# A change to a kernel

A Trainium2 kernel in raw Bass. Each change is traced through the code before it is run; then its result is given, and at the end why.

## The inputs

From the reference program:

~~~python
D_MODEL = 1024
BATCH = 1
SEQ = 512
DEPTH = 2
CHUNK = 64
N_MIXERS = 4
HEAD_DIM = 64
ROT_DIM = HEAD_DIM // 4
ROPE_THETA = 500000.0
NORM_EPS = 1e-6
QBLK = 128
NEG_INF = -1e30
A_HEADS = D_MODEL // HEAD_DIM
A_KV_HEADS = 4
WINDOW = 128
WIN_CHUNKS = WINDOW // CHUNK
B_HEADS = D_MODEL // (2 * HEAD_DIM)
C_HEADS = D_MODEL // HEAD_DIM
C_LOOKBACK = 8
MAX_REL = 256
D_HEADS = D_MODEL // HEAD_DIM
D_KV_HEADS = 4
IDX_HEADS = 8
IDX_DIM = 64
TOPK_MAX = 256
D_FF = 2816
CONV_W = 3
A_IN = (A_HEADS + 2 * A_KV_HEADS) * HEAD_DIM
B_IN = 3 * B_HEADS * 2 * HEAD_DIM
C_IN = 3 * C_HEADS * HEAD_DIM
D_IN = (D_HEADS + 2 * D_KV_HEADS) * HEAD_DIM + IDX_HEADS * IDX_DIM + IDX_DIM + IDX_HEADS
kernel_name = 'hybrid_chunk_causal_interleaved_trunk'
_drawn_inputs = setup_inputs
def setup_inputs(seed: int = 0) -> dict:
    key = jax.random.key(seed)
    ks = iter(jax.random.split(key, 32))
    f32 = jnp.float32
    def w(shape, fan_in):
        return jax.random.normal(next(ks), shape, f32) * fan_in ** -0.5
    def gain(shape):
        return 1.0 + 0.02 * jax.random.normal(next(ks), shape, f32)
    def small(shape, sc):
        return sc * jax.random.normal(next(ks), shape, f32)
    na, nb, nc, nd = (_n_layers_of(i) for i in range(N_MIXERS))
    x = jax.random.normal(next(ks), (BATCH, SEQ, D_MODEL), f32)
    offset = jax.random.randint(next(ks), (BATCH, 1), 0, 4096, dtype=jnp.int32)
    positions = (offset + jnp.arange(SEQ, dtype=jnp.int32)[None, :]).astype(jnp.int32)
    return {
        'x': x,
        'positions': positions,
        'attn_norm': gain((DEPTH, D_MODEL)),
        'ffn_norm': gain((DEPTH, D_MODEL)),
        'ffn_w_up': w((DEPTH, D_MODEL, 2 * D_FF), D_MODEL),
        'ffn_conv_w': w((DEPTH, CONV_W, D_FF), CONV_W),
        'ffn_conv_b': small((DEPTH, D_FF), 0.02),
        'ffn_w_down': w((DEPTH, D_FF, D_MODEL), D_FF),
        'a_w_in': w((na, D_MODEL, A_IN), D_MODEL),
        'a_sinks': small((na, A_HEADS), 0.5),
        'a_w_out': w((na, A_HEADS * HEAD_DIM, D_MODEL), A_HEADS * HEAD_DIM),
        'b_w_in': w((nb, D_MODEL, B_IN), D_MODEL),
        'b_lam_q1': small((nb, HEAD_DIM), 0.1),
        'b_lam_k1': small((nb, HEAD_DIM), 0.1),
        'b_lam_q2': small((nb, HEAD_DIM), 0.1),
        'b_lam_k2': small((nb, HEAD_DIM), 0.1),
        'b_subln': gain((nb, 2 * HEAD_DIM)),
        'b_w_out': w((nb, B_HEADS * 2 * HEAD_DIM, D_MODEL), B_HEADS * 2 * HEAD_DIM),
        'c_w_in': w((nc, D_MODEL, C_IN), D_MODEL),
        'c_rel_bias': small((nc, C_HEADS, 2 * MAX_REL + 1), 0.1),
        'c_w_out': w((nc, C_HEADS * HEAD_DIM, D_MODEL), C_HEADS * HEAD_DIM),
        'd_w_in': w((nd, D_MODEL, D_IN), D_MODEL),
        'd_idx_knorm': gain((nd, IDX_DIM)),
        'd_w_out': w((nd, D_HEADS * HEAD_DIM, D_MODEL), D_HEADS * HEAD_DIM),
        'final_norm': gain((D_MODEL,)),
    }
def setup_inputs(seed=0):
    import zlib
    import numpy as np
    out = dict(_drawn_inputs(seed))
    spreads = {}
    factors = {'attn_norm': 2.726,
     'ffn_conv_b': 3.625,
     'a_sinks': 64.0,
     'b_lam_q2': 190.151,
     'b_subln': 49.122,
     'final_norm': 23.215}
    for name, (base, spread) in spreads.items():
        noise = np.random.default_rng([zlib.crc32(name.encode()), seed]).standard_normal(out[name].shape)
        drawn = base * np.exp(spread * noise) if base else spread * noise
        out[name] = __import__('jax').numpy.asarray(drawn.astype(out[name].dtype))
    for name, factor in factors.items():
        out[name] = (out[name] * factor).astype(out[name].dtype)
    return out
~~~

## The kernel

This version passes the check below. Parts that the changes do not touch are left out, as marked.

~~~python
from contextlib import ExitStack
from itertools import chain
import math
import concourse.bass as bass
from concourse import mybir
P = 128
T = 512
NT = T // P
D = 1024
KC = D // P
HD = 64
UW = 384
F = 2816
FB = F // P
# ... lines 15 to 24 left out
UA, UB = 4, 8
# ... lines 26 to 32 left out
for _name, _n, _cols, _dmas, _cut in (
        ("attnA", UA, KC * UW, 3, 4), ("outA", OB, None, 1, 4),
        ("up0", FB, KC * 2 * P, 2, 1), ("down0", FB, D, 1, 2),
        ("attnB", UB, KC * UW, 3, 4), ("outB", OB, None, 1, 4),
        ("up1", FB, KC * 2 * P, 2, 1), ("down1", FB, D, 1, 2)):
# ... lines 38 to 42 left out
R_CONVW, R_CONVB, R_ATTN, R_FFN, R_SUBLN, R_ALL = 0, 66, 88, 96, 104, 105
# ... lines 44 to 67 left out
def trunk(nc, x, positions, attn_norm, ffn_norm, ffn_w_up, ffn_conv_w, ffn_conv_b, ffn_w_down,
# ... lines 69 to 71 left out
    with ctx:
# ... lines 73 to 84 left out
        h_hi = sb("h_hi", [P, KC, T], F32R)
        h_lo = sb("h_lo", [P, KC, T], F32R)
        w_hi = sb("w_hi", [P, 2, KC * UW], F32R)
        w_lo = sb("w_lo", [P, 2, KC * UW], F32R)
        xT = sb("xT", [P, KC, T])
        raw = sb("raw", [P, 2, KC * UW])
        htmp = sb("htmp", [P, 2, T])
        sq = sb("sq", [P, 2, T])
        rstd = sb("rstd", [P, T])
        vecs = sb("vecs", [P, 240])
        vecT = vecs[:, 0:2 * R_ALL].rearrange("p (l r) -> p l r", l=2)
# ... lines 96 to 102 left out
        ropeB = sq[:, 1, 0:NT * 6 * ROT].rearrange("p (t h d) -> p t h d", t=NT, h=6)
# ... lines 104 to 125 left out
        with ExitStack() as st:
            u_all = sb("u_all", [P, FB, T], F32, st)
# ... lines 128 to 135 left out
            x_tok = sb("x_tok", [P, NT, D], F32, st)
            grow = sb("grow", [KC, P], F32, st)
            vrow = sb("vrow", [P, 2, P], F32, st)
            pos_i = sb("pos_i", [NT, P], I32, st)
            pos_f = sb("pos_f", [NT, P], F32, st)
            posT = sb("posT", [P, NT], F32, st)
            x_ss = sb("x_ss", [P, NT], F32, st)
            invf = sb("invf", [P, HALF], F32, st)
            ang = sb("ang", [P, NT, HALF], F32, st)
            turns = sb("turns", [P, NT, HALF], F32, st)
            angneg = sb("angneg", [P, NT, HALF], F32, st)
            lam = sb("lam", [P, 4, HD], F32, st)
            sink_in = sb("sink_in", [P, UA * 4], F32, st)
            angcos = sb("angcos", [P, NT, HALF], F32, st)
        ps = ctx.enter_context(nc.psum_tensor("ps", [P, 8, T], F32))
        PJ, TB, OBK = (0, 1), 6, 7
# ... lines 152 to 157 stand in the diff
        vec_landed = sem("vec_landed")
        sink_landed = sem("sink_landed")
        lam_landed = sem("lam_landed")
        pos_landed = sem("pos_landed")
        raw_landed = [sem("raw_landed0"), sem("raw_landed1")]
        hi_done = sem("hi_done")
        lo_done = sem("lo_done")
        const_done = sem("const_done")
        kz_done = sem("kz_done")
        ident_done = sem("ident_done")
        pos_done = sem("pos_done")
        posT_tr = sem("posT_tr")
        posT_done = sem("posT_done")
        ang_done = sem("ang_done")
        trig_done = sem("trig_done")
        vecT_tr = sem("vecT_tr")
# ... lines 174 to 182 left out
        x_ready = sem("x_ready")
        sq_done = sem("sq_done")
# ... lines 185 to 188 left out
        hhi_done = sem("hhi_done")
        hlo_done = sem("hlo_done")
# ... lines 191 to 220 left out
        u_done = sem("u_done")
# ... lines 222 to 224 left out
        down_done = sem("down_done")
# ... lines 226 to 235 left out
        def first_x(kc, t=None):
# ... lines 237 to 245 left out
        def values(kind, dst, s, t, bank):
            src = ps[:, bank, 2 * P:UW]
# ... lines 248 to 299 left out
        NORM = {"A": 0, "F0": 1, "B": 2, "F1": 3}
# ... lines 301 to 308 left out
        def wait_used(eng, ph, i):
# ... lines 310 to 312 left out
            elif ph[:3] == "out":
                eng.wait_ge(oproj_done, KC * l + sum(OUT_BLOCKS[i]))
            elif ph[:2] == "up":
                eng.wait_ge(up_done, i + (FB * l + 1))
            elif isinstance(i, int) and i == FB - 1:
                eng.wait_ge(down_done, KC * (l + 1))
            else:
                eng.wait_ge(down_used, i + ((FB - 1) * l + 1))
        @block.sync
        def _(sp):
# ... lines 323 to 335 left out
            def load(ph, s, turn, wait):
# ... lines 337 to 339 left out
                elif wait == "before":
# ... lines 341 to 344 left out
                elif ph[:3] == "out":
# ... lines 346 to 351 left out
                elif ph[:2] == "up":
# ... lines 353 to 363 left out
            def vectors(l):
                n = CONVW * FB
                sp.dma_start(vrow[R_CONVW:R_CONVW + n, l, :],
                             ffn_conv_w[l].rearrange("c (f p) -> (c f) p", p=P)).then_inc(vec_landed, 16)
                sp.dma_start(vrow[R_CONVB:R_CONVB + FB, l, :],
                             ffn_conv_b[l].rearrange("(f p) -> f p", p=P)).then_inc(vec_landed, 16)
                sp.dma_start(vrow[R_ATTN:R_ATTN + KC, l, :],
# ... lines 371 to 430 left out
        def _(pe):
            def hi_lo(out_, a_hi, a_lo, b_hi, b_lo, start, stop):
                pe.matmul(out_, a_lo, b_hi, start=start, stop=False)
                pe.matmul(out_, a_hi, b_lo, start=False, stop=False)
                return pe.matmul(out_, a_hi, b_hi, start=False, stop=stop)
# ... lines 436 to 456 left out
                             ident[0:R_ALL, 0:R_ALL]).then_inc(vecT_tr, 1)
            def mean_square(norm):
                pe.wait_ge(ss_done, KC * norm)
                pe.matmul(ps[:, TB, :], ones_d, ssacc[:, :], start=True, stop=True)\
                  .then_inc(ms_done, 1)
            def mean_square_tok(norm):
                pe.wait_ge(ss_done, KC * norm)
                for t in range(NT):
                    ins = pe.matmul(ps[:, OBK, t:t + 1], ssacc[:, t * P:(t + 1) * P], ones_d[:, 0:1],
                                    start=True, stop=True)
                ins.then_inc(ms_done, 1)
            def projection(kind, u, s, tiles):
                ph = PHASE[kind]
                wh = w_hi[:, s, :].rearrange("p (k n) -> p k n", k=KC)
                wl = w_lo[:, s, :].rearrange("p (k n) -> p k n", k=KC)
                tile0 = NT * (u + UNIT0[kind])
# ... lines 473 to 481 stand in the diff
                        unit1 = isinstance(u, int) and u == 1 and t < 2
                        pe.wait_ge(vlo_done, tile0 + (t - NT + 1 if unit1 else t - 1))
# ... lines 484 to 495 stand in the diff
            def first_pair():
                wh = w_hi[:, 0, :].rearrange("p (k n) -> p k n", k=KC)
                wl = w_lo[:, 0, :].rearrange("p (k n) -> p k n", k=KC)
                pe.wait_ge(posT_done, 2)
                for kc in range(KC):
                    if kc % 2 == 0:
                        pe.wait_ge(lo_done, part_done("attnA", 0, kc // 2))
                    pe.wait_ge(hlo_done0, kc + 1)
                    for t in range(2):
                        tok = slice(t * P, (t + 1) * P)
                        ins = hi_lo(ps[:, t, 0:UW], h_hi[:, kc, tok], h_lo[:, kc, tok],
                                    wh[:, kc, :], wl[:, kc, :], start=(kc == 0), stop=(kc == KC - 1))
                        if kc == KC - 1:
                            ins.then_inc(proj_done, 1)
                    if kc >= FIRST_BACK:
                        for t in range(2, NT):
# ... lines 512 to 522 left out
            def transposes(bank, blocks, inputs):
                for (c, i) in zip(blocks, inputs):
                    ins = pe.transpose(ps[:, bank, c * P:(c + 1) * P], i, ident[:, :])
                return ins
            def fill_qk(kind, u, c):
# ... lines 528 to 534 left out
                elif not (isinstance(u, int) and u == 0):
# ... lines 536 to 538 left out
            def start_unit0(kind):
# ... lines 540 to 546 left out
                if kind == "B":
                    mean_square_tok(NORM["B"])
# ... lines 549 to 569 left out
            def scores_a(u, t):
# ... lines 571 to 575 left out
                    pe.wait_ge(plo_done, tile_no("A", u, t - 2))
                for j in range(2):
                    g, bank = 2 * t + j, s_bank(t) + j
                    masked = t == 0 and j == 0
                    for m, (a, b) in enumerate(((qt_lo, kz_hi), (qt_hi, kz_lo), (qt_hi, kz_hi))):
                        ins = pe.matmul(ps[:, bank, 0:2 * P], head_queries(a)[:, g, :, :], keys_of(b, t, j),
                                        start=(m == 0), stop=(m == 2 and not masked))
                    if masked:
                        out_ = ps[:, bank, 0:2 * P].rearrange("p (e k) -> p e k", e=2)[:, :, HD:P]
# ... lines 585 to 588 left out
                pe.wait_ge(p_done, tile_no("A", u, t))
                transposes(s_bank(t), (0, 2, 1, 3), [prob_a[:, t % 2, k * P:(k + 1) * P] for k in range(4)])\
                    .then_inc(ptr_done, 1)
            def values_a(u, t):
                pe.wait_ge(plo_done, tile_no("A", u, t))
# ... lines 594 to 600 left out
                for j in range(2):
# ... lines 602 to 606 left out
                    ins = hi_lo(ps[:, OBK, q], vh, vl, pt_hi[:, 0, q], pt_lo[:, 0, q], start=True, stop=True)
# ... lines 608 to 687 left out
                pe.wait_ge(plo_done, tile_no("B", u, t - 2))
# ... lines 689 to 701 left out
                pe.wait_ge(p_done, tile_no("B", u, t))
# ... lines 703 to 705 left out
                pe.wait_ge(plo_done, tile_no("B", u, NT - 1))
                pe.wait_ge(vlo_done, tile_no("B", u, NT - 1))
# ... lines 708 to 715 left out
            def mean_square_head(u, bank):
                pe.wait_ge(osqlo_done, u + 1)
                pe.matmul(ps[:, bank, :], ones_r[:, :], osq_lo, start=True, stop=False)
                pe.matmul(ps[:, bank, :], ones_r[:, :], osq_hi, start=False, stop=True)\
# ... lines 720 to 784 left out
            def out_products(l, dc, chunks):
                ph, (b, e) = ("outA", "outB")[l], out_block(dc)
                wh = w_hi[:, OUT_SLOT[b], 0:cols(ph, b)].rearrange("p (k n) -> p k n", k=KC)
                wl = w_lo[:, OUT_SLOT[b], 0:cols(ph, b)].rearrange("p (k n) -> p k n", k=KC)
                c = slice(e * P, (e + 1) * P)
                for kc in chunks:
                    ins = hi_lo(ps[:, OUT_BANKS[dc], :], wh[:, kc, c], wl[:, kc, c],
# ... lines 792 to 794 left out
            def bank_free(l, dc):
# ... lines 796 to 799 left out
                elif dc == 4:
                    pe.wait_ge(tlo_done, fill_no(*last, 1))
                elif dc == 5:
# ... lines 803 to 805 left out
                elif dc == 0:
                    pe.wait_ge(exp_done, tile_no(*last, 2))
                elif dc == 1:
                    pe.wait_ge(plo_done, tile_no(*last, 2))
                elif dc == 2:
                    pe.wait_ge(exp_done, tile_no(*last, 3))
                elif dc == 6:
# ... lines 813 to 815 left out
                elif l == 1:
# ... lines 817 to 856 left out
            def up_pair(l, r, is_first):
                ph, norm = f"up{l}", NORM["F0"] if l == 0 else NORM["F1"]
                for s in range(2):
                    pe.wait_ge(lo_done, part_done(ph, r * 2 + s))
                    if not is_first:
                        pe.wait_ge(u_done, r * 2 + (FB * l + s - 1))
                    wh = w_hi[:, s, 0:cols(ph)].rearrange("p (k g n) -> p k g n", k=KC, g=2)
                    wl = w_lo[:, s, 0:cols(ph)].rearrange("p (k g n) -> p k g n", k=KC, g=2)
                    if is_first:
                        pe.wait_ge(x_ready, KC * norm + 5)
                    order = [(g, kc) for g in range(2) for kc in range(KC)]
                    if is_first and s == 0:
                        order.sort(key=lambda x: x[1])
                    for g, kc in order:
                        if is_first and s == 0 and g == 0:
                            pe.wait_ge(hlo_done, KC * norm + kc + 1)
                        ins = hi_lo(ps[:, 2 * s + g, :], wh[:, kc, g, :], wl[:, kc, g, :],
                                    h_hi[:, kc, :], h_lo[:, kc, :], start=(kc == 0),
                                    stop=(kc == KC - 1))
                    ins.then_inc(up_done, 1)
                    if is_first and s == 0:
                        mean_square(norm)
            def down_pair(l, r, is_first, is_last):
# ... lines 880 to 889 stand in the diff
                    if (s, part) not in begun:
                        pe.wait_ge(lo_done, part_done(ph, r * 2 + s, part))
                        if not begun & {(s, 0), (s, 1)}:
                            pe.wait_ge(ulo_done, r * 2 + (FB * l + s + 1))
                        begun.add((s, part))
                    if is_first and s == 0 and dc in (0, 2):
                        pe.wait_ge(u_done, FB * (l + 1) - (1 if dc == 0 else 0))
                    c = slice(dc * P, (dc + 1) * P)
                    ins = hi_lo(ps[:, dc, :], w_hi[:, s, c], w_lo[:, s, c],
                                u_hi[:, s, :], u_lo[:, s, :], start=(is_first and s == 0),
# ... lines 900 to 906 stand in the diff
                    for c in range(4):
                        pe.matmul(ps[:, 2 * t + h, c * P:(c + 1) * P], xT[:, 4 * h + c, t * P:(t + 1) * P],
                                  ident[:, :], is_transpose=True, start=(c == 0), stop=False)
            def down_tok_pair(r, is_first, is_last):
                ph = "down1"
                if is_first:
                    order = [(0, 2), (0, 3), (0, 0), (0, 1)] + [(1, t) for t in range(NT)]
                elif is_last:
                    order = [(0, 0), (0, 1), (1, 0), (0, 2), (1, 1), (0, 3), (1, 2), (1, 3)]
                else:
                    order = [(s, t) for s in range(2) for t in range(NT)]
                if is_first:
                    seed(2)
                    seed(3)
                begun = set()
                for s, t in order:
                    if s not in begun:
                        pe.wait_ge(lo_done, part_done(ph, r * 2 + s))
                        pe.wait_ge(ulo_done, r * 2 + (FB + s + 1))
                        begun.add(s)
                    if is_first and s == 0 and t < 2:
                        pe.wait_ge(u_done, 2 * FB - 1 + t)
                        seed(t)
                    tok = slice(t * P, (t + 1) * P)
                    for h in range(2):
                        c = slice(h * T, (h + 1) * T)
                        ins = hi_lo(ps[:, 2 * t + h, :], u_hi[:, s, tok], u_lo[:, s, tok],
                                    w_hi[:, s, c], w_lo[:, s, c], start=False, stop=(is_last and s == 1))
                        if is_last and s == 1:
                            ins.then_inc(down_done, 1)
                    if not (is_last and s == 1) and (s, t) == [x for x in order if x[0] == s][-1]:
                        ins.then_inc(down_used, 1)
            def feed_forward(l):
                up_pair(l, 0, True)
                with pe.Fori(1, FB // 2) as r:
                    up_pair(l, r, False)
                if l == 0:
                    down_pair(l, 0, True, False)
                    with pe.Fori(1, FB // 2 - 1) as r:
                        down_pair(l, r, False, False)
                    down_pair(l, FB // 2 - 1, False, True)
                else:
                    down_tok_pair(0, True, False)
                    with pe.Fori(1, FB // 2 - 1) as r:
                        down_tok_pair(r, False, False)
                    down_tok_pair(FB // 2 - 1, False, True)
# ... lines 953 to 962 left out
        def _(act):
            def high(ph, s, turn, used=None, c=0, wait=None):
# ... lines 965 to 968 left out
                if used is not None and c == 0:
                    wait_used(act, *used)
                if c == 0 if wait is None else wait:
                    act.wait_ge(raw_landed[s], landed(ph, s, turn) if isinstance(turn, int)
                                else turn * (16 * PHASES[ph][3]) + landed(ph, s, 0))
                act.activation(w_hi[:, s, at], raw[:, s, at], ACT.Copy).then_inc(hi_done, 1)
            def high_after(ph, b, c=0):
                if ph[:3] == "out":
                    high(*((ORDER[ORDER.index(ph) + 1], 0, 0), (ph, 1, 1), (ORDER[ORDER.index(ph) + 1], 1, 0))[b],
                         (ph, b), c)
                elif b + 2 < n_blocks(ph):
                    high(ph, b % 2, b // 2 + 1, (ph, b), c)
                elif ph != ORDER[-1]:
                    high(ORDER[ORDER.index(ph) + 1], b % 2, 0, (ph, b), c)
            def high_whole(ph, b):
                for c in range(4):
# ... lines 985 to 995 stand in the diff
                act.activation(dst, src, ACT.Ln, bias=eps[:, :], scale=scale).then_inc(ln_done, 1)
                act.wait_ge(ln_done, norm + 1)
                act.activation(dst, dst, ACT.Exp, scale=-0.5).then_inc(rstd_done, 1)
            def take(kind, u, s, t):
                n = u * NT + (NT * UNIT0[kind] + t)
                if isinstance(u, int) and u == 0 and t == 0:
                    act.wait_ge(rstd_done, NORM[kind] + 1)
                act.wait_ge(proj_done, n + 1)
                b = pj(u, t)
                bank, scale = ps[:, b, :], rstd_tok[:, t:t + 1]
                if kind == "A":
                    act.activation(qk[:, t, 5 * HD:6 * HD], bank[:, 4 * HD:5 * HD], ACT.Copy, scale=scale)
                    act.activation(qk[:, t, 0:5 * HD], bank[:, 0:5 * HD], ACT.Copy, scale=scale)
                else:
                    act.activation(qk[:, t, 0:2 * P], bank[:, 0:2 * P], ACT.Copy, scale=scale)
                dst, src = values(kind, v_hi, s, t, b)
                act.activation(dst, src, ACT.Copy, scale=scale).then_inc(proj_out, 1)
            def high_qk(kind, u, c):
                act.wait_ge(tr_done, fill_no(kind, u, c))
                src = ps[:, qk_bank(kind, u, c), :]
                if kind == "A" and c == 2:
                    for e in range(2):
                        rows = slice(e * HD, (e + 1) * HD)
                        ins = act.activation(keys_by_parity(kz_hi[rows, e, :]), src[rows, :]
                                             .rearrange("p (t par k) -> p t par k", t=NT, par=2), ACT.Copy)
                elif kind == "A":
                    ins = act.activation(head_queries(qt_hi)[:, :, c, :], src.rearrange("p (g q) -> p g q", g=2 * NT),
                                         ACT.Copy)
                else:
                    ins = act.activation(qt_hi[:, c, :], src, ACT.Copy)
                ins.then_inc(thi_done, 1)
            def shift_v(u, half):
# ... lines 1028 to 1031 left out
                act.activation(dst, src.bitcast(F32), ACT.Copy).then_inc(vhi2_done, 1)
            def high_p(kind, u, t):
                act.wait_ge(ptr_done, tile_no(kind, u, t))
                if kind == "B" and t == 0 and u:
                    act.wait_ge(pv_done, tile_no("B", u - 1, NT - 1))
                act.activation(*probs(kind, pt_hi if kind == "A" else pb_hi, t), ACT.Copy).then_inc(phi_done, 1)
            def exps_a(u, t):
                act.wait_ge(nb_done, NT * u + t + 1)
                act.activation(es[:, t, :], sd[:, t, :], ACT.Exp)
                for e in range(2):
                    for j in range(2):
                        k = 2 * e + j
                        ins = act.activation(prob_a[:, t % 2, k * P:(k + 1) * P],
                                             ps[:, s_bank(t) + j, e * P:(e + 1) * P], ACT.Exp,
                                             bias=nb[:, t, k:k + 1], scale=SCALE,
                                             accum_out=rowsum[:, t, k:k + 1])
                ins.then_inc(exp_done, 1)
            def exps_b(u, t):
                n = (t + 1) * P
                act.wait_ge(nb_done, u * NT + (NT * UNIT0["B"] + t + 1))
                for e in range(2):
                    ins = act.activation(half_probs(t, e), ps[:, s_bank(t) + e, 0:n],
                                         ACT.Exp, bias=nb[:, t, e:e + 1], scale=SCALE,
# ... lines 1055 to 1061 left out
            def trigonometry():
# ... lines 1063 to 1065 left out
                act.activation(sin16[:, :, 0:HALF], ang[:, :, :], ACT.Sin, scale=-1.0)
                act.activation(sin16[:, :, HALF:ROT], ang[:, :, :], ACT.Sin).then_inc(trig_done, 1)
            def square_tokens(t):
# ... lines 1069 to 1071 left out
                act.activation(sq[:, :, :].rearrange("p a b -> p (a b)"), x_tok[:, t, :], ACT.Square,
                               accum_out=x_ss[:, t:t + 1]).then_inc(x_sq, 1)
            def gained0(pair, kc):
                act.wait_ge(x_ready if pair else x_ready0, kc + 1)
                at = pair_cols(pair)
                act.activation(h_hi[:, kc, at], xT[:, kc, at], ACT.Copy,
                               scale=vecT[:, 0, R_ATTN + kc:R_ATTN + kc + 1])\
                   .then_inc(hhi_done if pair else hhi_done0, 1)
# ... lines 1080 to 1095 left out
            rsqrt(NORM["A"], rstd_tok[:, :], x_ss[:, :], 1.0 / D)
# ... lines 1097 to 1111 left out
            def high_out_a(u, t):
                act.wait_ge(pv_done, NT * u + t + 1)
                for e in range(2):
                    dst, src = outputs_a(ot_hi, u, t, e)
                    ins = act.activation(dst, src, ACT.Copy)
# ... lines 1117 to 1198 left out
            def after_out(l):
                ph, norm = ("outA", "outB")[l], NORM["F0"] if l == 0 else NORM["F1"]
                for dc in range(KC):
                    gained(norm, dc, vecT[:, l, R_FFN + dc:R_FFN + dc + 1])
# ... lines 1203 to 1206 left out
                        high_after(ph, 0)
                    square(norm, dc)
                high_after(ph, 2)
                rsqrt(norm, rstd[:, :], ps[:, TB, :])
            def high_u(l, s, f):
                act.wait_ge(u_done, f + (FB * l + 1))
                act.activation(u_hi[:, s, :], u_all[:, bass.ds(f, 1), :], ACT.Copy).then_inc(uhi_done, 1)
            def silu(l, s, f):
                act.wait_ge(conv_done, f + (FB * l + 1))
                act.activation(gated[:, s, :], conv[:, s, :], ACT.Silu).then_inc(silu_done, 1)
            def feed_forward(l):
                up, down = f"up{l}", f"down{l}"
                act.preload_act_table_set("silu_and_others")
                with act.Fori(0, FB // 2 - 1) as r:
                    for s in range(2):
                        high(up, s, r + 1, (up, r * 2 + s))
# ... lines 1223 to 1230 stand in the diff
                    for s in range(2):
                        wait_used(act, down, r * 2 + s)
                        high_u(l, s, r * 2 + (s + 2))
                        for c in range(parts(down)):
                            high(down, s, r + 1, None, c)
# ... lines 1236 to 1242 stand in the diff
                        high("attnB", 0, 0, (down, FB - 2), dc - 2, wait=False)
                for dc in range(KC):
                    square(NORM["B"], dc)
                high_whole(down, FB - 1)
                act.preload_act_table_set("natural_log_exp_and_others")
                rsqrt(NORM["B"], rstd_tok[:, :], ps[:, OBK, 0:NT])
            after_out(0)
            feed_forward(0)
            def square_head(u):
                act.wait_ge(pv_done, tile_no("B", u, NT - 1))
                act.activation(sq[:, 0, :], ps[:, OBK, :], ACT.Square).then_inc(osq_done, 1)
            def high_square(u):
                act.wait_ge(osq_done, u + 1)
                act.activation(osq_hi[:, :], sq[:, 0, :], ACT.Copy).then_inc(osqhi_done, 1)
            def log_head(u):
                act.wait_ge(oms_done, u + 1)
                bank = LAST_MS if u == UB - 1 else TB
                act.activation(rstd[:, :], ps[:, bank, :], ACT.Ln, bias=eps[:, :], scale=float(D // P))\
                   .then_inc(oln_done, 1)
            def root_head(u):
                act.wait_ge(oln_done, u + 1)
                act.activation(rstd[:, :], rstd[:, :], ACT.Exp, scale=-0.5).then_inc(orstd_done, 1)
            def high_out_b(u):
                act.wait_ge(otmp_done, u + 1)
                act.activation(ot_hi[:, bass.ds(u, 1), :], htmp[:, 0, :], ACT.Copy).then_inc(ohi_done, 1)
# ... lines 1268 to 1344 left out
            for t in range(NT):
                for h in range(2):
                    act.wait_ge(down_done, KC + 2 * t + h + 1)
                    act.activation(sq[:, h, :], ps[:, 2 * t + h, :], ACT.Square,
# ... lines 1349 to 1351 left out
                act.activation(y_rstd[:, t:t + 1], y_ss[:, t, 1:2], ACT.Ln, bias=y_bias[:, t:t + 1],
                               scale=1.0 / D).then_inc(y_ln, 1)
                act.wait_ge(y_ln, t + 1)
                act.activation(y_rstd[:, t:t + 1], y_rstd[:, t:t + 1], ACT.Exp, scale=-0.5).then_inc(y_root, 1)
        @block.vector
        def _(dve):
            own = Chain(dve, dve_self)
            def low_w(ph, s, i, c=0):
# ... lines 1360 to 1364 left out
                dve.tensor_tensor(w_lo[:, s, at], raw[:, s, at], w_hi[:, s, at].bitcast(F32),
                                  ALU.subtract).then_inc(lo_done, 1)
            def low_after(ph, b, c=0):
                if ph[:3] == "out":
                    low_w(*((ORDER[ORDER.index(ph) + 1], 0, 0), (ph, 1, 2), (ORDER[ORDER.index(ph) + 1], 1, 1))[b], c)
                elif b + 2 < n_blocks(ph):
                    low_w(ph, b % 2, b + 2, c)
                elif ph != ORDER[-1]:
                    low_w(ORDER[ORDER.index(ph) + 1], b % 2, b % 2, c)
            def low_whole(ph, b):
                for c in range(4):
                    low_after(ph, b, c)
            def add_squares(norm, dc):
                n = KC * (norm - 1) + dc
                dve.wait_ge(sq_done, n + 1)
                if dc == 0:
                    dve.tensor_copy(ssacc[:, :], sq[:, 0, :]).then_inc(ss_done, 1)
                    return
                if n:
                    dve.wait_ge(ss_done, n)
                dve.tensor_tensor(ssacc[:, :], ssacc[:, :], sq[:, dc % 2, :], ALU.add)\
# ... lines 1386 to 1393 stand in the diff
                x_ = qk[:, :, 0:nh * HD].rearrange("p t (h d) -> p t h d", h=nh)
                c = cos16[:, :, :].unsqueeze(2)
                s = sin16[:, :, :].unsqueeze(2)
                a, b = ropeA[:, :, 0:nh, :], ropeB[:, :, 0:nh, :]
                lo, hi = slice(0, HALF), slice(HALF, ROT)
                dve.wait_ge(proj_out, u * NT + (NT * (UNIT0[kind] + 1)))
                own.mark(dve.tensor_tensor(a, x_[:, :, :, 0:ROT], c.broadcast_to((P, NT, nh, ROT)), ALU.mult))
                own.mark(dve.tensor_tensor(b[:, :, :, lo], x_[:, :, :, hi],
                                           s[:, :, :, lo].broadcast_to((P, NT, nh, HALF)), ALU.mult))
                own.link(dve.tensor_tensor(b[:, :, :, hi], x_[:, :, :, lo],
                                           s[:, :, :, hi].broadcast_to((P, NT, nh, HALF)), ALU.mult))
                dve.tensor_tensor(x_[:, :, :, 0:ROT], a, b, ALU.add).then_inc(rope_done, 1)
            def low_v(kind, u, s, t):
                dve.wait_ge(proj_out, u * NT + (NT * UNIT0[kind] + t + 1))
                b = pj(u, t)
                dst, src = values(kind, v_lo, s, t, b)
                dve.scalar_tensor_tensor(out=dst, in0=src, scalar=rstd_tok[:, t:t + 1],
                                         in1=values(kind, v_hi, s, t, b)[0].bitcast(F32), op0=ALU.mult,
                                         op1=ALU.subtract).then_inc(vlo_done, 1)
            def low_qk(kind, u, c):
# ... lines 1414 to 1423 left out
                elif kind == "A":
# ... lines 1425 to 1441 left out
            def maxima_a(u, t):
# ... lines 1443 to 1447 left out
                own.link(dve.scalar_tensor_tensor(out=nb[:, t, :], in0=den[:, t, :], scalar=SCALE,
                                                  in1=sink, op0=ALU.mult, op1=ALU.min))
                dve.tensor_tensor(sd[:, t, :], nb[:, t, :], sink, ALU.subtract).then_inc(nb_done, 1)
            def divide_a(u, t):
# ... lines 1452 to 1456 left out
                dve.tensor_tensor(p, p, r, ALU.mult).then_inc(p_done, 1)
            def maxima_b(u, t):
# ... lines 1459 to 1462 left out
                dve.tensor_scalar(nb[:, t, 0:2], den[:, t, 0:2], SCALE, None, ALU.mult)\
                   .then_inc(nb_done, 1)
            def combine_b(u, t):
                dve.wait_ge(exp_done, u * NT + (NT * UNIT0["B"] + t + 1))
                own.link(dve.reciprocal(rden[:, t, 0:2], rowsum[:, t, 0:2]))
                own.link(dve.tensor_scalar(rden[:, t, 2:3], rden[:, t, 1:2], neglam[:, :], None, ALU.mult))
                p0, p1 = half_probs(t, 0), half_probs(t, 1)
                own.link(dve.tensor_scalar(p1, p1, rden[:, t, 2:3], None, ALU.mult))
                dve.scalar_tensor_tensor(out=p0, in0=p0, scalar=rden[:, t, 0:1], in1=p1, op0=ALU.mult,
# ... lines 1472 to 1477 left out
            dve.tensor_copy(vecT[:, 0, R_ATTN:R_ATTN + KC], ps[:, 1, 0:KC]).then_inc(posT_done, 1)
            dve.wait_ge(posT_done, 2)
            def angles():
                dve.wait_ge(posT_done, 1)
                dve.wait_ge(const_done, 1 + HALF)
                own.link(dve.tensor_tensor(ang[:, :, :], posT[:, :].unsqueeze(2).broadcast_to((P, NT, HALF)),
                                           invf[:, :].unsqueeze(1).broadcast_to((P, NT, HALF)), ALU.mult))
                own.link(dve.tensor_scalar(turns[:, :, :], ang[:, :, :], 1.0 / (2 * math.pi), ROUND,
                                           ALU.mult, ALU.add))
                own.link(dve.tensor_scalar(turns[:, :, :], turns[:, :, :], ROUND, None, ALU.subtract))
                for part in TWO_PI_PARTS:
                    own.link(dve.scalar_tensor_tensor(out=ang[:, :, :], in0=turns[:, :, :], scalar=-part,
                                                      in1=ang[:, :, :], op0=ALU.mult, op1=ALU.add))
                own.link(dve.tensor_scalar(ang[:, :, :], ang[:, :, :], PI_BELOW, -PI_BELOW, ALU.min, ALU.max))
                own.link(dve.tensor_scalar(angneg[:, :, :], ang[:, :, :], -1.0, None, ALU.mult))
                own.link(dve.tensor_tensor(angneg[:, :, :], ang[:, :, :], angneg[:, :, :], ALU.max))
                dve.tensor_scalar(angcos[:, :, :], angneg[:, :, :], -1.0, math.pi / 2, ALU.mult, ALU.add)\
                   .then_inc(ang_done, 1)
            def copy_x(pair, kc):
                dve.wait_ge(x_tr if pair else x_tr0, kc // 2 * 2 + 2)
                dve.tensor_copy(xT[:, kc, pair_cols(pair)], first_x(kc)).then_inc(x_ready if pair else x_ready0, 1)
            def low_h0(pair, kc):
                dve.wait_ge(hhi_done if pair else hhi_done0, kc + 1)
                at = pair_cols(pair)
                dve.scalar_tensor_tensor(out=h_lo[:, kc, at], in0=xT[:, kc, at],
                                         scalar=vecT[:, 0, R_ATTN + kc:R_ATTN + kc + 1],
                                         in1=h_hi[:, kc, at].bitcast(F32), op0=ALU.mult,
                                         op1=ALU.subtract).then_inc(hlo_done if pair else hlo_done0, 1)
# ... lines 1506 to 1521 left out
            def little_vectors():
                dve.wait_ge(vecT_tr, 1)
                dve.tensor_copy(vecT[:, 0, 0:R_ATTN], ps[:, TB, 0:R_ATTN])
                dve.tensor_copy(vecT[:, 0, R_FFN:R_SUBLN], ps[:, TB, R_FFN:R_SUBLN]).then_inc(vecT_done, 1)
                dve.tensor_copy(vecT[:, 1, :], ps[:, TB, P:P + R_ALL]).then_inc(vecT_done, 1)
                dve.wait_ge(sink_landed, 16)
                for c in range(2):
                    rows = slice(c * HD, (c + 1) * HD)
                    src = sink_in[rows, :].rearrange("p (u c e) -> p u c e", u=UA, c=2)[:, :, c, :]
                    own.link(dve.tensor_scalar(nsink[rows, :].rearrange("p (u e j) -> p u e j", u=UA, e=2),
                                               src.unsqueeze(3).broadcast_to((HD, UA, 2, 2)), -1.0, None,
                                               ALU.mult))
            def lambda_sums():
                dve.wait_ge(lam_landed, 64)
                for i in range(2):
                    ins = dve.tensor_tensor_reduce(lam[:, 2 * i, :], lam[:, 2 * i, :], lam[:, 2 * i + 1, :],
                                                   1.0, 0.0, ALU.mult, ALU.add, lam_s[:, i:i + 1])
# ... lines 1539 to 1541 left out
            def lambda_of_sums():
# ... lines 1543 to 1545 left out
                own.link(dve.tensor_scalar(gainB[:, :], vecT[:, 1, R_SUBLN:R_SUBLN + 1], 1.0 - LAMBDA_INIT,
                                           None, ALU.mult))
# ... lines 1548 to 1656 left out
            little_vectors()
            for c in range(QFILLS["A"]):
                low_qk("A", 0, c)
            low_v("A", 1, 1, 0)
            lambda_sums()
            maxima_a(0, 0)
            maxima_a(0, 1)
            divide_a(0, 0)
            weights_a(0, 0)
            lambda_of_sums()
            for u in range(UA - 2):
                unit_a(u)
            unit_a_before_last(UA - 2)
            unit_a_last(UA - 1)
            def add_to_stream(norm, done, n, banks, gain, weights):
                late = KC + 1 if norm == NORM["B"] else 2 if gain else 1
# ... lines 1673 to 1682 stand in the diff
            def after_out(l):
                def weights(dc):
                    ph = ("outA", "outB")[l]
                    if 1 <= dc < 3:
                        low_after(ph, 1, 2 * dc - 2)
                        low_after(ph, 1, 2 * dc - 1)
                    elif dc == 4:
                        low_after(ph, 0)
                    elif dc == KC + 1:
                        low_after(ph, 2)
                add_to_stream(NORM["F0"] if l == 0 else NORM["F1"], oproj_done, KC * l, OUT_BANKS,
                              (l, R_FFN), weights)
            def low_u(l, s, f):
                dve.wait_ge(uhi_done, f + (FB * l + 1))
                dve.tensor_tensor(u_lo[:, s, :], u_all[:, bass.ds(f, 1), :].rearrange("p a b -> p (a b)"),
                                  u_hi[:, s, :].bitcast(F32), ALU.subtract).then_inc(ulo_done, 1)
            def gate(l, s, f):
                def w(row):
                    return vecT[:, l, bass.ds(f + row, 1)]
                a, c = normed[:, s, :], conv[:, s, :]
                dve.wait_ge(up_done, f + (FB * l + 1))
                own.link(dve.tensor_tensor(a, ps[:, 2 * s, :], rstd[:, :], ALU.mult))
                own.link(dve.tensor_scalar(c, a, w(R_CONVW + 2 * FB), w(R_CONVB), ALU.mult, ALU.add))
                own.link(dve.scalar_tensor_tensor(out=c[:, 1:], in0=a[:, 0:T - 1], scalar=w(R_CONVW + FB),
                                                  in1=c[:, 1:], op0=ALU.mult, op1=ALU.add))
                dve.scalar_tensor_tensor(out=c[:, 2:], in0=a[:, 0:T - 2], scalar=w(R_CONVW),
                                         in1=c[:, 2:], op0=ALU.mult, op1=ALU.add).then_inc(conv_done, 1)
                dve.wait_ge(conv_done, f + (FB * l + 1))
                own.link(dve.tensor_tensor(a, ps[:, 2 * s + 1, :], rstd[:, :], ALU.mult))
                dve.wait_ge(silu_done, f + (FB * l + 1))
                dve.tensor_tensor(u_all[:, bass.ds(f, 1), :].rearrange("p a b -> p (a b)"), gated[:, s, :],
                                  a, ALU.mult).then_inc(u_done, 1)
            def feed_forward(l):
                up, down = f"up{l}", f"down{l}"
                dve.wait_ge(rstd_done, (NORM["F0"] if l == 0 else NORM["F1"]) + 1)
                with dve.Fori(0, FB // 2 - 1) as r:
                    own.enter(r, 8)
                    for s in range(2):
                        gate(l, s, r * 2 + s)
# ... lines 1722 to 1730 stand in the diff
                        for c in range(parts(down)):
                            low_w(down, s, r * 2 + (s + 2), c)
                def weights(dc):
                    if 1 <= dc < 5:
                        low_w("attnB", 0, 0, (dc + 1) % 4)
                if l == 0:
                    add_to_stream(NORM["B"], down_done, 0, range(KC), (1, R_ATTN), weights)
                    low_whole(down, FB - 1)
            after_out(0)
            feed_forward(0)
            def norm_head(u):
                dve.wait_ge(orstd_done, u + 1)
                dve.scalar_tensor_tensor(out=htmp[:, 0, :], in0=ps[:, OBK, :], scalar=gainB[:, :],
                                         in1=rstd[:, :], op0=ALU.mult, op1=ALU.mult).then_inc(otmp_done, 1)
            def low_square(u):
                dve.wait_ge(osqhi_done, u + 1)
                dve.tensor_tensor(osq_lo, sq[:, 0, :], osq_hi.bitcast(F32),
# ... lines 1748 to 1832 left out
            def base(t):
                dve.wait_ge(y_sq, 2 * t + 1)
                dve.tensor_scalar(y_bias[:, t:t + 1], y_ss[:, t, 0:1], 1.0 / D, EPS, ALU.mult, ALU.add)\
# ... lines 1836 to 1838 left out
            for t in range(NT):
                dve.wait_ge(y_root, t + 1)
                for h in range(2):
                    dve.scalar_tensor_tensor(out=x_tok[:, t, h * T:(h + 1) * T], in0=ps[:, 2 * t + h, :],
                                             scalar=y_rstd[:, t:t + 1], in1=gain_end[:, h, :], op0=ALU.mult,
                                             op1=ALU.mult).then_inc(y_out, 1)
# ... lines 1845 to 1868 left out
~~~

## The check

Each version is built for the chip and then run in the instruction-level simulator with its race detector on. The run must end, and the outputs must be finite and agree with the reference within bounds. A version can fail by a data race, a semaphore race, a deadlock, NaN or inf, wrong values, a read of memory that it has not written, or a refusal by the build. The simulator fills memory that was never written with NaN and refuses most reads of bytes that still belong to an earlier tile.

## Change 1, to the kernel above

~~~diff
--- before.py
+++ after.py
@@ -152,6 +152,8 @@
         OUT_BANKS = (3, 2, 5, 0, 1, TB, 4, OBK)
         LAST_MS = 4
         OUT_AHEAD = (6, 7)
+        def turned(dc):
+            return (dc + KC // 2) % KC
         def s_bank(t):
             return 2 + 2 * (t % 2)
         x_landed = [sem(f"x_landed{t}") for t in range(NT)]
@@ -473,9 +475,12 @@
                 coming = tiles[0] == 0
                 first_unit = isinstance(u, int) and u == 0
                 order = [(t, kc) for t in tiles for kc in range(KC)]
-                if first_unit and (coming or kind == "A"):
+                if first_unit and coming:
+                    order.sort(key=lambda x: turned(x[1]))
+                elif first_unit and kind == "A":
                     order.sort(key=lambda x: x[1])
                 n = 0
+                kc0, kc1 = order[0][1], order[-1][1]
                 for t, kc in order:
                     tok = slice(t * P, (t + 1) * P)
                     if kc == 0 and not first_unit:
@@ -484,12 +489,12 @@
                     if t == 0 and kc % 2 == 0:
                         pe.wait_ge(lo_done, part_done(ph, u, turn_of(ph, u, kc // 2)))
                     if first_unit and t == (2 if kind == "A" else 0):
-                        pe.wait_ge(hlo_done, KC * NORM[kind] + kc + 1)
+                        pe.wait_ge(hlo_done, KC * NORM[kind] + (turned(kc) if kind == "B" else kc) + 1)
                     for m, (a, b) in enumerate(((h_lo, wh), (h_hi, wl), (h_hi, wh))):
                         ins = pe.matmul(ps[:, pj(u, t), 0:UW], a[:, kc, tok], b[:, kc, :],
-                                        start=(kc == 0 and m == 0), stop=(kc == KC - 1 and m == 2))
+                                        start=(kc == kc0 and m == 0), stop=(kc == kc1 and m == 2))
                         n += 1
-                        if kc == KC - 1 and m == 2:
+                        if kc == kc1 and m == 2:
                             ins.then_inc(proj_done, 1)
                         if n % 4 == 0:
                             yield
@@ -880,10 +885,13 @@
                 ph = f"down{l}"
                 order = [(s, dc) for s in range(2) for dc in range(KC)]
                 if is_first:
-                    order = [(0, dc) for dc in [*range(4, KC), *range(4)]] + order[KC:]
+                    h = KC // 2
+                    order = [(0, dc) for dc in [*range(h, KC), 0, 1]] + [(1, dc) for dc in range(h, KC)] + \
+                            [(0, 2), (0, 3)] + [(1, dc) for dc in range(h)]
                 if is_last:
                     h = KC // 2
                     order = order[:h] + [(1 - k, dc + h * k) for dc in range(h) for k in range(2)] + order[-h:]
+                    order = [(s, turned(dc)) for s, dc in order]
                 begun = set()
                 for s, dc in order:
                     part = dc * parts(ph) // KC
@@ -900,7 +908,7 @@
                                 stop=(is_last and s == 1))
                     if is_last and s == 1:
                         ins.then_inc(down_done, 1)
-                    elif dc == (3 if is_first and s == 0 else KC - 1):
+                    elif dc == (3 if is_first or is_last else KC - 1):
                         ins.then_inc(down_used, 1)
             def seed(t):
                 for h in range(2):
@@ -985,11 +993,13 @@
                     high_after(ph, b, c)
             def gained(norm, dc, gain):
                 act.wait_ge(x_ready, KC * norm + dc + 1)
-                act.activation(h_hi[:, dc, :], xT[:, dc, :], ACT.Copy, scale=gain).then_inc(hhi_done, 1)
+                j = turned(dc) if norm == NORM["B"] else dc
+                act.activation(h_hi[:, j, :], xT[:, j, :], ACT.Copy, scale=gain).then_inc(hhi_done, 1)
             def square(norm, dc):
                 if KC * (norm - 1) + dc >= 2:
                     act.wait_ge(ss_done, KC * (norm - 1) + dc - 1)
-                act.activation(sq[:, dc % 2, :], xT[:, dc, :], ACT.Square).then_inc(sq_done, 1)
+                j = turned(dc) if norm == NORM["B"] else dc
+                act.activation(sq[:, dc % 2, :], xT[:, j, :], ACT.Square).then_inc(sq_done, 1)
             def rsqrt(norm, dst, src, scale=1.0):
                 if norm != NORM["A"]:
                     act.wait_ge(ms_done, norm)
@@ -1223,8 +1233,12 @@
                         silu(l, s, r * 2 + s)
                 for s in range(2):
                     high_whole(up, FB - 2 + s)
-                    silu(l, s, FB - 2 + s)
-                    high_u(l, s, s)
+                    if l == 0 and s == 1:
+                        high_u(l, s, s)
+                        silu(l, s, FB - 2 + s)
+                    else:
+                        silu(l, s, FB - 2 + s)
+                        high_u(l, s, s)
                 if l == 1:
                     act.preload_act_table_set("natural_log_exp_and_others")
                 with act.Fori(0, FB // 2 - 1) as r:
@@ -1236,7 +1250,8 @@
                 if l == 1:
                     return
                 for dc in range(KC):
-                    gained(NORM["B"], dc, vecT[:, 1, R_ATTN + dc:R_ATTN + dc + 1])
+                    j = turned(dc)
+                    gained(NORM["B"], dc, vecT[:, 1, R_ATTN + j:R_ATTN + j + 1])
                     if dc < 2:
                         high("attnB", 0, 0, None, 2 + dc, wait=(dc == 0))
                     elif dc < 4:
@@ -1386,8 +1401,9 @@
                    .then_inc(ss_done, 1)
             def low_h(norm, kc, gain):
                 dve.wait_ge(hhi_done, KC * norm + kc + 1)
-                dve.scalar_tensor_tensor(out=h_lo[:, kc, :], in0=xT[:, kc, :], scalar=gain,
-                                         in1=h_hi[:, kc, :].bitcast(F32), op0=ALU.mult,
+                j = turned(kc) if norm == NORM["B"] else kc
+                dve.scalar_tensor_tensor(out=h_lo[:, j, :], in0=xT[:, j, :], scalar=gain,
+                                         in1=h_hi[:, j, :].bitcast(F32), op0=ALU.mult,
                                          op1=ALU.subtract).then_inc(hlo_done, 1)
             def rope(kind, u):
                 nh = 6 if kind == "A" else 4
@@ -1673,10 +1689,12 @@
                 for dc in range(KC + late):
                     if dc < KC:
                         dve.wait_ge(done, n + dc + 1)
-                        dve.tensor_tensor(xT[:, dc, :], xT[:, dc, :], ps[:, banks[dc], :],
+                        j = turned(dc) if norm == NORM["B"] else dc
+                        dve.tensor_tensor(xT[:, j, :], xT[:, j, :], ps[:, banks[j], :],
                                           ALU.add).then_inc(x_ready, 1)
                     if gain and 1 <= dc <= KC:
-                        low_h(norm, dc - 1, vecT[:, gain[0], gain[1] + dc - 1:gain[1] + dc])
+                        j = gain[1] + (turned(dc - 1) if norm == NORM["B"] else dc - 1)
+                        low_h(norm, dc - 1, vecT[:, gain[0], j:j + 1])
                     weights(dc)
                     if dc >= late:
                         add_squares(norm, dc - late)
@@ -1722,9 +1740,14 @@
                         low_w(up, s, r * 2 + (s + 2))
                 own.leave(FB // 2 - 1)
                 for s in range(2):
-                    gate(l, s, FB - 2 + s)
-                    low_whole(up, FB - 2 + s)
-                    low_u(l, s, s)
+                    if l == 0 and s == 1:
+                        low_whole(up, FB - 2 + s)
+                        low_u(l, s, s)
+                        gate(l, s, FB - 2 + s)
+                    else:
+                        gate(l, s, FB - 2 + s)
+                        low_whole(up, FB - 2 + s)
+                        low_u(l, s, s)
                 with dve.Fori(0, FB // 2 - 1) as r:
                     for s in range(2):
                         low_u(l, s, r * 2 + (s + 2))
~~~

### Trace

1. The hunks in order:
 - `turned(dc)` is `(dc + 4) % 8`, giving 4,5,6,7,0,1,2,3.
 - `projection`: order, `hlo_done` waits and start/stop of unit 0, writing `ps[:, pj(u, t)]`.
 - `down_pair`: order of first and last pair, banks 0 to 7, place of the `down_used` increment.
 - `gained`, `square`: index `j` on `h_hi` and `xT`.
 - ACT tail of up0: `high_u` before `silu` for s=1.
 - ACT gain column `R_ATTN + j`.
 - `low_h`: index `j` on `h_lo`, `xT`, `h_hi`.
 - `add_to_stream`: `xT[j]`, `banks[j]`, gain column.
 - DVE tail of up0: `low_whole`, `low_u` before `gate` for s=1.

2. First pair of `down_pair`. The order is (0,4..7),(0,0),(0,1),(1,4..7),(0,2),(0,3),(1,0..3). Does every bank start before it accumulates? `start=(is_first and s == 0)`; each (1,dc) follows its (0,dc), so yes. `down_used` fires at (0,3) and (1,3), each the last use of its slot: values 1 and 2, which is what `wait_used` asks for blocks 0 and 1. Banks 0,1 wait `u_done` 21 at dc=0. Banks 2,3 wait 22 at dc=2. Between them only banks 4..7 are touched, and those were started earlier in the list.

3. Last pair. Before turning: (0,0..3),(1,0),(0,4),(1,1),(0,5),(1,2),(0,6),(1,3),(0,7),(1,4..7). Turned: (0,4..7),(1,4),(0,0),(1,5),(0,1),(1,6),(0,2),(1,7),(0,3),(1,0..3). `down_done` counts chunks 4,5,6,7,0,1,2,3. `down_used` fires once, at (0,3), the last s=0 product, making 21. Middle pairs keep `KC - 1`. The `part` waits ask part 1 first, a higher `lo_done` value that also covers part 0. This closes.

4. Does the swapped up0 tail make a cycle? ACT runs `high_whole(up, 21)`, `high_u(0,1,1)`, `silu(21)`; DVE runs `low_whole(up, 21)`, `low_u(0,1,1)`, `gate(21)`. `high_whole` waits `up_done` 22; PE reaches that with `u_done` 20 (r=10, s=1: 20+1-1). `high_u` needs `u_done` 2, long met. `low_u` needs `uhi_done` 2, incremented before `silu`. `gate(21)` then feeds `conv_done` 22, `silu` answers, `u_done` 22 follows. PE at (1,4) needs `ulo_done` 2 and the down0 block 1 parts, both before gate 21. No cycle. Whether `u_hi[:, 1]` or `u_lo[:, 1]` shares bytes with `conv`, `gated` or `normed` is in left-out lines.

5. `add_to_stream` for norm B. Trip dc=0: waits `down_done` 1, adds `ps[:, 4]` into `xT[4]`, `x_ready` 17. Trip dc=1: adds bank 5, then `low_h(norm, 0)` on chunk 4, then the lo part of attnB with c=2. Trip dc=4: adds bank 0, `x_ready` 21. Trip dc=5: bank 1, 22. Trip dc=7: bank 3, 24. The gain column is `R_ATTN + turned(dc - 1)` on DVE and `R_ATTN + turned(dc)` on ACT, so the same chunk gets the same gain. The `banks[j]` index agrees with `ps[:, dc, :]` in `down_pair`. Values and counts agree here.

6. `gained` and `square`. `gained` waits `x_ready` 16+dc+1, which is exactly the add of chunk `turned(dc)`. `h_hi[:, j]` was last read by up0, before any `down_done` in PE order. `square` uses the sequence number for the `sq` slot and `j` for the source; `add_squares` sums all eight, so order matters only in rounding.

7. attnB weights. DVE produces low parts c = 2,3,0,1 on trips 1..4. ACT produces parts 2,3 with no used-wait, columns 1536 to 3071, clear of down0's 1024 columns; part 0 waits `down_used` 21, which step 3 supplies. Projection asks kc = 4,6,0,2 in turn, i.e. parts 2,3,0,1, the production order. `turn_of` itself is left out.

8. Projection of unit 0 of B, tiles from 0. The order becomes kc=4 for its tiles, then 5,6,7,0,1,2,3. `kc0`=4, `kc1`=3, so the first matmul of each bank carries start and the last carries stop. For every other unit `order[0][1]` is 0 and `order[-1][1]` is 7, as before. For the first kc the wait is `hlo_done` 16+0+1 = 17.

9. Which bank does that first matmul write, and is it free? `first_pair` writes unit 0 of A to `ps[:, t, 0:UW]` for t=0,1, and `take` reads `ps[:, pj(u, t)]`; `pj` has no kind argument. `PJ` is `(0, 1)`. The unit 1 wait `t - NT + 1` for t<2 also ties its tile t to unit 0's tile t. So pj(0,0)=0 and pj(0,1)=1 for B too, although the body of `pj` is left out.

10. What orders the write of bank 0 after DVE's read of it? The printed bank wait on `vlo_done` is under `not first_unit`, so unit 0 skips it. What remains is `lo_done` for part 2 and `hlo_done` 17. In the old order `hlo_done` 17 came from `low_h(norm, 0)` on trip dc=1, after the adds of banks 0 and 1 on trips 0 and 1: exactly the two banks needed. In the new order the same value follows the adds of banks 4 and 5 only. Bank 0 is read on trip 4 and bank 1 on trip 5.

11. Can PE get there early? It must first finish the down products, ending with (1,3) and `down_done` 8. That orders PE's own writes, not DVE's reads. By trip 1 DVE has met both remaining waits. DVE still has adds, `low_h` and `low_w` of trips 2 to 4 before it reads bank 0. So PE may issue `start=True` on bank 0 while `ps[:, 0]` is unread. The Trainium skill's PSUM page says hardware does not arbitrate two engines on one bank and quadrant, and that a semaphore must guard it.

12. Could another wait stand in between? The first `hlo_done` wait that implies the bank 0 add is 20 (trip 4 does the add, then `low_h` of position 3), reached at kc=7, the fourth kc. `mean_square_tok` waits `ss_done` 16, which would cover all adds, but it feeds `rstd_tok` through ACT's Ln. Whether it or some `x_ready` wait precedes the first projection lies in left-out lines 540 to 546. The old order needed no such wait for banks 0 and 1, and the diff adds none.

13. Weighing. Down order, counts, gains and the swapped tail hold up. The fault is the turned release of banks: projection B begins in banks 0 and 1, which `add_to_stream` now empties on trips 4 and 5, while the only printed guards are `lo_done` for part 2 and `hlo_done` 17. That is an unordered PE write against a DVE read of PSUM, so the forecast is a data race, with clobbered sums behind it. The remaining doubt is a wait in the left-out start of `start_unit0`.

Verdict before the run: it fails with a data race (chance of passing: 22 in 100).

### Result

The version failed with a data race.

~~~text
PsumBankConflict: PSUM bank conflict (core 0): DVE READ(ps) and the earlier PE WRITE(ps) both use PSUM bank 0, partitions 0-31, and nothing orders them: the earlier instruction is PE instruction #2548 and engine DVE is only synchronized with PE instructions through #2532.
Prior Instruction I-2025 :  PE Matmult wait:S[hlo_done]>=18 out=[dt.float32@ps_set:[[4096, 128], [1, 384]]] in=[dt.float32r@w_hi_set+1920:[[6144, 128], [1, 384]], dt.float32r@h_lo_set+2560:[[4096, 128], [1, 128]]] start_tensor_calc=False stop_tensor_calc=False tile_size=(128, 128) tile_position=(0, 0) 
Current Instruction I-6269 : DVE TensorTensor wait:S[down_done]>=5 out=[dt.float32@xT_set:[[4096, 128], [1, 512]]] in=[dt.float32@xT_set:[[4096, 128], [1, 512]], dt.float32@ps_set:[[4096, 128], [1, 512]]] op=AluOpType.add  update:S[x_ready]++1
~~~

## Trying a fix

Steps 10 and 11 found it: the DVE read waiting `down_done` >= 5 is trip dc=4's add of bank 0, and PE #2548, waiting `hlo_done` >= 18, is tile 0's kc=5. Each tile's first product must wait for its own bank's add: `x_ready` 21 or 22.

~~~diff
--- before.py
+++ after.py
@@ -491,4 +491,6 @@
                     if first_unit and t == (2 if kind == "A" else 0):
                         pe.wait_ge(hlo_done, KC * NORM[kind] + (turned(kc) if kind == "B" else kc) + 1)
+                    if first_unit and coming and kc == kc0:
+                        pe.wait_ge(x_ready, KC * NORM[kind] + turned(pj(u, t)) + 1)
                     for m, (a, b) in enumerate(((h_lo, wh), (h_hi, wl), (h_hi, wh))):
                         ins = pe.matmul(ps[:, pj(u, t), 0:UW], a[:, kc, tok], b[:, kc, :],
~~~

`x_ready` 21 and 22 follow the adds that read banks 0 and 1, so both first writes come after the reads. All down products precede these waits, and `add_to_stream` reaches trip 5 without a later PE result, so no cycle is visible. Tiles 2 and 3 likely follow `hlo_done` 24, behind every add. The remaining risk is a fault in left-out code, such as `turn_of`, that this race hid. Chance of passing: 87 in 100.

The patched version passed the check.

The passing run confirms that the two `x_ready` waits close the race and that the waits bring no deadlock; the patched version was not run on a chip. The patch cures the fault, since each wait names the add that empties the tile's own bank. It gives up an overlap: unit 0 of B can no longer begin projecting during trips 1 to 3. One wait for 22 before the tiles would also serve. The reading of tile 1's bank rests on the left-out body of `pj`.

## Why change 1 failed

The rule comes from the message and the Trainium skill's PSUM page: accesses by two different engines to one bank in the same 32-partition quadrant must be ordered, which takes a semaphore between the engines. Before the change, trips 0 and 1 of `add_to_stream` emptied banks 0 and 1, so `hlo_done` 17 covered both without a wait of its own. The fault is real on the chip too: DVE can add overwritten sums, or the two engines can collide in the bank.

The trace in hindsight. One detail is false: step 11 puts the adds, `low_h` and `low_w` of trips 2 to 4 before the read of bank 0, but the add of trip 4 is that read, so only trips 2 and 3 come before it. The conclusion does not change. Step 10 and the rest of step 11 decided the case, and they hold. Step 12 puts the first implying wait at 20, at kc=7; the message catches a product inside that gap. Step 9 rested on the left-out body of `pj`; the output in bank 0 confirms it for tile 0. Step 12's doubt about a guard in left-out `start_unit0` is settled: PE had written the bank while nothing ordered DVE's read. Step 4 left open whether buffers share bytes in the swapped tail; the patched version keeps that tail and passes, so the check finds no race there.

To carry over. When a change reorders the chunks that a consumer drains from PSUM, map each drain trip to its bank and recheck which bank's release each reused semaphore count now implies for the next writer.
